# A change to a kernel

A Trainium2 kernel in Tile. Each change is traced through the code before it is run; then its result is given, and at the end why.

## The inputs

From the reference program:

~~~python
D_MODEL = 1024
BATCH = 1
SEQ = 256
DEPTH = 1
GRID_W = 64
CTX_LEN = 256
HEAD_DIM = 64
ATT_HEADS = 8
ATT_KV_HEADS = 2
ATT_GROUPS = ATT_HEADS // ATT_KV_HEADS
ATT_DIM = ATT_HEADS * HEAD_DIM
KV_DIM = ATT_KV_HEADS * HEAD_DIM
WINDOW = 128
BLOCK = 128
ROPE_BASE = 10000.0
ATT_SCALE = HEAD_DIM ** -0.5
NEG_INF = -1e30
RWKV_HEADS = 8
RWKV_DIM = RWKV_HEADS * HEAD_DIM
DECAY_LORA = 64
ICL_LORA = 64
GATE_LORA = 128
GN_EPS = 64e-5
N_EXPERTS = 32
TOP_K = 4
D_EXPERT = D_MODEL
SWIGLU_LIMIT = 7.0
SWIGLU_ALPHA = 1.702
MOE_BLOCK = 128
RMS_EPS = 1e-6
ATT_COLS = ATT_DIM + 2 * KV_DIM
RWKV_SIZES = (RWKV_DIM, RWKV_DIM, RWKV_DIM, DECAY_LORA, DECAY_LORA, ICL_LORA, ICL_LORA, GATE_LORA)
RWKV_COLS = sum(RWKV_SIZES)
RWKV_OFFSETS = tuple(int(o) for o in np.cumsum(RWKV_SIZES)[:-1])
GATE_COLS = 2 * D_MODEL
PROJ_COLS = ATT_COLS + RWKV_COLS + GATE_COLS
F32 = jnp.float32
kernel_name = 'hybrid_gqa_rwkv7_moe_diffusion_layer'
~~~

The reference program's inputs, by name, type and shape:

~~~text
x: float32 [1, 256, 1024]
c: float32 [1, 1024]
ctx: float32 [1, 256, 1024]
c_ctx: float32 [1024]
w_ada: float32 [1, 1024, 6144]
b_ada: float32 [1, 6144]
g_pre_mix: float32 [1, 1024]
g_post_mix: float32 [1, 1024]
g_pre_ffn: float32 [1, 1024]
g_post_ffn: float32 [1, 1024]
w_in: float32 [1, 1024, 4736]
b_in: float32 [1, 4736]
mu_prev: float32 [1, 1920]
mu_next: float32 [1, 1920]
att_sinks: float32 [1, 8]
w0_f: float32 [1, 512]
w0_b: float32 [1, 512]
w2_f: float32 [1, 64, 512]
w2_b: float32 [1, 64, 512]
a0_f: float32 [1, 512]
a0_b: float32 [1, 512]
a2_f: float32 [1, 64, 512]
a2_b: float32 [1, 64, 512]
g2: float32 [1, 128, 512]
k_k: float32 [1, 512]
k_a: float32 [1, 512]
r_k: float32 [1, 8, 64]
ln_x_w: float32 [1, 512]
ln_x_b: float32 [1, 512]
w_up_att: float32 [1, 512, 1024]
w_up_rwkv: float32 [1, 512, 1024]
w_out: float32 [1, 1024, 1024]
w_router: float32 [1, 1024, 32]
b_router: float32 [1, 32]
w_gate_up: float32 [1, 32, 1024, 2048]
b_gate_up: float32 [1, 32, 2048]
w_down: float32 [1, 32, 1024, 1024]
b_down: float32 [1, 32, 1024]
~~~

## The kernel

This version passes the check below. Parts that the changes do not touch are left out, as marked.

~~~python
import math
from contextlib import ExitStack
import concourse.bass as bass
import concourse.tile as tile
from concourse import mybir
from concourse._compat import with_exitstack
F32 = mybir.dt.float32
I32 = mybir.dt.int32
AF = mybir.ActivationFunctionType
ALU = mybir.AluOpType
PSUM = bass.MemoryType.PSUM
AX = mybir.AxisListType
D = 1024
T = 256
NE = 32
HD = 64
ATT_SCALE = HD ** -0.5
GN_EPS = 64e-5
RMS_EPS = 1e-6
LIMIT = 7.0
ALPHA = 1.702
EH = math.exp(-0.5)
SLOT = 64
K0, WL, AL, R0, V0, GL, KA, VA, Q0, G0 = 0, 4, 5, 6, 10, 14, 15, 16, 17, 22
NT_IN = 38
_PC = {}
def _layout():
    o = 0
    for name, n in (("c", 16), ("bada", 16), ("gpre", 8), ("rb", 15), ("mup", 15), ("mun", 15),
                    ("qb", 4), ("kb", 1), ("w0", 8), ("a0", 8), ("kk", 4), ("ka", 4), ("rk", 4),
                    ("lnw", 4), ("lnb", 4), ("gb", 16)):
        _PC[name] = (o, n)
        o += n
    return o
NPC = _layout()
CO = {}
def _clayout():
    o = 0
    for name, n in (("bones", 128), ("cen", 128), ("rot", 128), ("cos", 256), ("sin", 256),
                    ("am0", 128), ("am1", 128), ("sm0", 128), ("sm1", 128), ("scan", 512)):
        CO[name] = (o, n)
        o += n
    o = 2048
    for name, n in (("ident", 128), ("tri", 128), ("one", 2)):
        CO[name] = (o, n)
        o += n
    return o
NCO = _clayout()
@with_exitstack
def kernel_body(ctx: ExitStack, tc: tile.TileContext, A, out, dbg=None, stop=None):
    nc = tc.nc
    PE, V, S, G = nc.tensor, nc.vector, nc.scalar, nc.gpsimd
    dma = nc.sync.dma_start
    def mm(o, lhsT, rhs, start=True, stop=True):
        PE.matmul(o, lhsT, rhs, start=start, stop=stop)
    def show(name, ap):
        if dbg is not None and name in dbg:
            dma(dbg[name], ap)
    psum = ctx.enter_context(tc.tile_pool(name="psum", bufs=1, space=PSUM))
    heap = ctx.enter_context(tc.tile_pool(name="heap", bufs=1))
    work = ctx.enter_context(tc.tile_pool(name="work", bufs=1))
    keep = ctx.enter_context(tc.tile_pool(name="keep", bufs=1))
    dram = ctx.enter_context(tc.tile_pool(name="dram", bufs=1, space=bass.MemoryType.DRAM))
    banks = {"pm": 3, "pf": 2, "pa": 3}
    works = {"wz": 4, "we": 5}
    def view(t, shape, p0=0):
        n = 1
        for d in shape[1:]:
            n *= d
        v = t[p0:p0 + shape[0], 0:n]
        if len(shape) == 3:
            v = v.rearrange("p (a b) -> p a b", b=shape[2])
        elif len(shape) == 4:
            v = v.rearrange("p (a b c) -> p a b c", b=shape[2], c=shape[3])
        return v
    def bank(tag, shape=(128, 512)):
        return view(psum.tile([128, 512], F32, tag=tag, name=tag, bufs=banks[tag]), shape)
    def U(slot, name, shape=(128, 2048)):
        return view(heap.tile([128, 2048], F32, tag="u" + slot, name=name), shape)
    def W(tag, name, shape):
        return view(work.tile([128, 520], F32, tag=tag, name=name, bufs=works[tag]), shape)
    def small(name, n, bufs=2):
        return work.tile([128, n], F32, tag=name, name=name, bufs=bufs)
    cst2 = keep.tile([128, NCO - 2048], F32, name="cst2")
    pc = keep.tile([128, NPC], F32, name="pc")
# ... lines 86 to 99 left out
    def C(name, a=0, b=None):
        o, n = CO[name]
        t = cst
        if o >= 2048:
            t, o = cst2, o - 2048
        return t[:, o + a:o + (n if b is None else b)]
    def P(name, i=0, n=None):
        o, m = _PC[name]
        return pc[:, o + i:o + i + (1 if n is None else n)]
    ident = C("ident")
    silu = keep.tile([128, 8, 2], F32, name="silu")
    cT = keep.tile([128, 8, 32], F32, name="cT")
    G.memset(cT, 0.0)
    cv = P("c", 0, 16).rearrange("p (k r) -> p k r", r=2)
    S.activation(silu, cv, AF.Tanh, scale=0.5)
    V.tensor_scalar(silu, silu, 1.0, 0.5, op0=ALU.add, op1=ALU.mult)
    V.tensor_tensor(cT[:, :, 0:2], silu, cv, op=ALU.mult)
    def rms_scale(src, slot):
        junk = U(slot, "junk", (128, D))
        ss = small("ss", 1, 4)
        S.activation(junk, src, AF.Square, accum_out=ss)
        V.tensor_scalar(ss, ss, 1.0 / D, RMS_EPS, op0=ALU.mult, op1=ALU.add)
        S.activation(ss, ss, AF.Sqrt)
        V.reciprocal(ss, ss)
        return ss
    def mean_scale(ss):
        V.tensor_tensor(ss[:, 0:1], ss[:, 0:1], ss[:, 1:2], op=ALU.add)
        V.tensor_scalar(ss[:, 0:1], ss[:, 0:1], 1.0 / D, RMS_EPS, op0=ALU.mult, op1=ALU.add)
        S.activation(ss[:, 0:1], ss[:, 0:1], AF.Sqrt)
        V.reciprocal(ss[:, 0:1], ss[:, 0:1])
    hTs = [U(f"h{i}", f"hT{i}", (128, 4, 512)) for i in range(2)]
    def hT(k):
        return hTs[k // 4][:, k % 4, :]
    for i in range(4):
        rs = rms_scale(xin[i], "a5")
        V.tensor_scalar(xin[i], xin[i], rs, None, op0=ALU.mult)
# ... lines 136 to 143 left out
    mod = keep.tile([128, 2, 2, 4, 2], F32, name="mod")
# ... lines 145 to 172 left out
    pairs = {}
    def load_in(ti):
        p = ti // 2
        if p not in pairs:
            n = len(pairs)
            pairs[p] = U(("w0", "w1", "t0")[n if n < 3 else (n - 3) % 2], "win", (128, 2, 1024))
            dma(pairs[p], A["win"][p].rearrange("p a k c -> p a (k c)"))
        return pairs[p][:, ti % 2].rearrange("p (k c) -> p k c", c=128)
    def proj(ti, n, tag="pf", ps=None, ks=range(8)):
        w = load_in(ti)
        if ps is None:
            ps = bank(tag, (128, n))
        for k in ks:
            mm(ps, w[:, k, :], hT(k)[:, 0:n], k == 0, k == 7)
        return ps
    for ti in range(0, 6, 2):
# ... lines 189 to 192 left out
    lora = U("a1", "lora", (128, 3, 512))
# ... lines 194 to 199 left out
    if stop == "hT":
        return
    for ti in range(6):
        proj(ti, 512, ps=first[ti], ks=range(4, 8))
    dpc = keep.tile([128, 64], F32, name="dpc")
    c0, bc0, hw0, ha0, hka, oka = (dpc[:, a:b] for a, b in ((0, 15), (15, 30), (30, 38), (38, 46), (46, 50), (50, 54)))
    nkkc, qb8 = dpc[:, 54:58], dpc[:, 58:62]
    V.tensor_tensor(c0, P("mup", 0, 15), P("mun", 0, 15), op=ALU.add)
    V.tensor_scalar(c0, c0, -1.0, 1.0, op0=ALU.mult, op1=ALU.add)
    V.tensor_tensor(bc0, P("rb", 0, 15), c0, op=ALU.mult)
    V.tensor_scalar(hw0, P("w0", 0, 8), 0.5, None, op0=ALU.mult)
    V.tensor_scalar(ha0, P("a0", 0, 8), 0.5, None, op0=ALU.mult)
    V.tensor_scalar(hka, P("ka", 0, 4), 0.5, None, op0=ALU.mult)
    V.tensor_scalar(oka, P("ka", 0, 4), -0.5, 1.0, op0=ALU.mult, op1=ALU.add)
    V.tensor_scalar(nkkc, P("kk", 0, 4), -1.0, None, op0=ALU.mult)
    V.tensor_scalar(qb8, P("qb", 0, 4), ATT_SCALE, None, op0=ALU.mult)
    hgb = keep.tile([128, 16], F32, name="hgb")
    V.tensor_scalar(hgb, P("gb", 0, 16), 0.5, None, op0=ALU.mult)
    sinks = keep.tile([128, 8], F32, name="sinks")
    dma(sinks, A["sinks"].partition_broadcast(128))
    bvr = keep.tile([128, 128], F32, name="bvr")
    dma(bvr, A["bv"].partition_broadcast(128))
    ones = keep.tile([128, 128], F32, name="ones")
    G.memset(ones, 1.0)
    def shifted(ti, n, dst):
        ps = first[ti] if ti < 6 else proj(ti, n)
        ns = n // 256
        zp = W("wz", "zp", (128, 2, 258))
        G.memset(zp[:, 0:ns, 0:258:257], 0.0)
        u = W("wz", "zu", (128, 512))
        psv = ps.rearrange("p (s t) -> p s t", t=256)
        uv = u[:, 0:n].rearrange("p (s t) -> p s t", t=256)
        S.activation(zp[:, 0:ns, 1:257], psv, AF.Identity, bias=P("rb", ti))
        S.activation(uv, psv, AF.Identity, bias=bc0[:, ti:ti + 1], scale=c0[:, ti:ti + 1])
        V.scalar_tensor_tensor(uv, zp[:, 0:ns, 0:256], P("mup", ti), uv, op0=ALU.mult, op1=ALU.add)
        V.scalar_tensor_tensor(dst.rearrange("p (s t) -> p s t", t=256), zp[:, 0:ns, 2:258], P("mun", ti), uv,
                               op0=ALU.mult, op1=ALU.add)
    kf, nkk = U("a3", "kf", (128, 4, 512)), U("a4", "nkk", (128, 4, 512))
    misc = U("a2", "thal", (128, 4, 512))
    th, al, gl = misc[:, 0], misc[:, 1], misc[:, 2, 0:256]
    rks = U("a5", "rks", (128, 2, 4, 256))
    rf, ksum = rks[:, 0], rks[:, 1]
    vf = U("a6", "vf", (128, 4, 512))
    for j in range(4):
        shifted(K0 + j, 512, kf[:, j])
    shifted(WL, 512, th)
    shifted(AL, 512, al)
    for j in range(4):
        sq = W("wz", "sq", (128, 512))
        S.activation(sq, kf[:, j], AF.Square, scale=P("kk", j))
        ps = bank("pm")
        mm(ps, C("bones"), sq)
        S.activation(nkk[:, j], ps, AF.Sqrt)
    S.activation(th, th, AF.Tanh)
    for j in range(4):
        V.tensor_scalar(nkk[:, j], nkk[:, j], 1e-12, None, op0=ALU.max)
        V.reciprocal(nkk[:, j], nkk[:, j])
        V.scalar_tensor_tensor(nkk[:, j], kf[:, j], nkkc[:, j:j + 1], nkk[:, j], op0=ALU.mult, op1=ALU.mult)
    dr_mod = dram.tile([4, 1024], F32, name="drmod")
    ada = {}
    def ada_tile(b, k, slot):
        if k == 0:
            ada[b] = U("q0", "acc")
        acc = ada[b]
        w = U(slot, "wb")
        dma(w, A["wada2"][b, k])
        if k == 0:
            V.tensor_scalar(acc, w, cT[:, k, 0:1], None, op0=ALU.mult)
        else:
            V.scalar_tensor_tensor(acc, w, cT[:, k, 0:1], acc, op0=ALU.mult, op1=ALU.add)
        if k < 7:
            return
        mbg = [W("wz", "mbg", (128, 512)) for _ in range(2)]
        for i in range(2):
            dma(mbg[i], A["mrow"][b, i])
        ps = bank("pa")
        for j in range(4):
            mm(ps[32 * j:32 * j + 32], ones[:, 0:32], acc[:, j * 512:(j + 1) * 512])
        V.tensor_tensor(mbg[0], ps, mbg[0], op=ALU.add)
        V.scalar_tensor_tensor(mbg[0], mbg[0], C("one", b, b + 1), mbg[1], op0=ALU.add, op1=ALU.mult)
        dma(dr_mod[2 * b:2 * b + 2].rearrange("a (h n) -> (a h) n", n=512), mbg[0][0:128:32])
    for k in range(8):
        ada_tile(0, k, ("b0", "b1", "j0", "j1", "x0", "s1")[k % 6])
    LCP = keep.tile([128, 4, 2, 8], F32, name="LCP")
    LCl = keep.tile([64, 2, 8, 8], F32, name="LCl")
    sc0 = [U(f"s{d}", f"sc0{d}", (128, 8, 4, 64)) for d in range(2)]
    bkt0 = [U(f"b{d}", f"bkt0{d}", (128, 8, 4, 64)) for d in range(2)]
    dr_ch = dram.tile([2, 4, 128, 4, 448], F32, name="drch")
    dr_m = [dram.tile([2, 64, 8, 4, 64], F32, name=f"dm{s}") for s in range(2)]
    nfeat = [0]
    def chunks(t):
        return t.rearrange("p (c t) -> p c t", t=64)
    def feat(j, d):
        dp = slice(d * 64, d * 64 + 64)
        o = 1 - d
        i = nfeat[0]
        nfeat[0] += 1
        fac = U(f"j{i % 2}", "fac")
        bk = [view(fac[:, q * 512:(q + 1) * 512], (128, 4, 128)) for q in range(2)]
        a0 = view(fac[:, 1024:1280], (128, 4, 64))
        ax = view(fac[:, 1280:1792], (128, 4, 128))
        ps = bank("pm")
        mm(ps, lora[dp, 0, j * 128:(j + 1) * 128], th[dp])
        tm = U("t0", "tm", (128, 4, 512))
        ld, cb, ti, kfac = (tm[:, q] for q in range(4))
        S.activation(ld, ps, AF.Tanh, scale=0.5, bias=hw0[:, d * 4 + j:d * 4 + j + 1])
        G.tensor_scalar(ld, ld, -0.5 * EH, -0.5 * EH, op0=ALU.mult, op1=ALU.add)
        if d == 0:
            V.tensor_tensor_scan(cb, C("scan"), ld, 0.0, ALU.mult, ALU.add)
        else:
            V.tensor_tensor_scan(cb[:, ::-1], C("scan"), ld[:, ::-1], 0.0, ALU.mult, ALU.add)
        Ee = W("we", "Ee", (128, 8, 65))
        Ei = W("we", "Ei", (128, 8, 64))
        G.memset(Ee[:, :, 64 * d:64 * d + 1], 1.0)
        S.activation(Ee[:, :, o:o + 64], chunks(cb), AF.Exp)
        S.activation(Ei, chunks(cb), AF.Exp, scale=-1.0)
        if d == 0:
            G.tensor_copy(LCP[:, j, 0, 1:8], Ee[:, 0:7, 64])
            G.tensor_copy(LCP[:, j, 0, 0:1], Ee[:, 7:8, 64])
        else:
            G.tensor_copy(LCP[:, j, 1, 0:7], Ee[:, 1:8, 0])
            G.tensor_copy(LCP[:, j, 1, 7:8], Ee[:, 7:8, 0])
        ps = bank("pm")
        mm(ps, lora[dp, 1, j * 128:(j + 1) * 128], al[dp])
        S.activation(ti, ps, AF.Tanh, scale=0.5, bias=ha0[:, d * 4 + j:d * 4 + j + 1])
        S.activation(kfac, ti, AF.Identity, scale=hka[:, j:j + 1], bias=oka[:, j:j + 1])
        G.tensor_tensor(kfac, kfac, kf[:, j], op=ALU.mult)
        if d == 0:
            G.tensor_copy(ksum[:, j], kfac[:, 0:256])
        else:
            G.tensor_tensor(ksum[:, j], ksum[:, j], kfac[:, 0:256], op=ALU.add)
        V.scalar_tensor_tensor(ti, ti, 1.0, nkk[:, j], op0=ALU.add, op1=ALU.mult)
        tiv, kv, nkv = chunks(ti), chunks(kfac), chunks(nkk[:, j])
        Ex = Ee[:, :, d:d + 64]
        for s in range(2):
            cs = slice(4 - 4 * s, 8 - 4 * s)
            V.scalar_tensor_tensor(bk[s][:, :, 0:64], tiv[:, cs], -0.5, Ei[:, cs], op0=ALU.mult, op1=ALU.mult)
            V.tensor_tensor(bk[s][:, :, 64:128], kv[:, cs], Ei[:, cs], op=ALU.mult)
            V.tensor_tensor(a0 if s == 0 else ax[:, :, 0:64], nkv[:, cs], Ex[:, cs], op=ALU.mult)
        V.tensor_tensor(ax[:, :, 64:128], chunks(rf[:, j]), Ee[:, 0:4, o:o + 64], op=ALU.mult)
        xt = U("x0", "xt", (128, 4, 448))
        for par in range(2):
            pr = slice(par * 64, par * 64 + 64)
            h = 2 * j + par
            ps = bank("pm", (128, 4, 64))
            for c in range(4):
                mm(ps[:, c, :], bk[0][pr, c, :], a0[pr, c, :])
            V.tensor_tensor(sc0[d][:, h], ps, C(f"sm{d}", 0, 64).unsqueeze(1).to_broadcast([128, 4, 64]), op=ALU.mult)
            ps = bank("pm", (128, 4, 128))
            for c in range(4):
                mm(ps[:, c, :], bk[1][pr, c, :], ax[pr, c, :])
            V.tensor_tensor(xt[:, :, par * 128:par * 128 + 128], ps,
                            C(f"sm{d}").unsqueeze(1).to_broadcast([128, 4, 128]), op=ALU.mult)
        for s in range(2):
            ps = bank("pm", (128, 4, 128))
            for c in range(4):
                PE.transpose(ps[:, c, :], bk[s][:, c, :], ident)
            if s == 0:
                S.activation(bkt0[d][:, 2 * j:2 * j + 2].rearrange("p h c k -> p c h k"),
                             ps.rearrange("p c (h k) -> p c h k", h=2), AF.Copy)
            else:
                S.activation(xt[:, :, 256:384], ps, AF.Copy)
        dma(dr_m[0][d, :, 2 * j:2 * j + 2], sc0[d][0:64, 2 * j:2 * j + 2])
        for par in range(2):
            dma(dr_m[1][d, :, 2 * j + par], xt[0:64, :, par * 128:par * 128 + 64])
        for par in range(2):
            pr = slice(par * 64, par * 64 + 64)
            lc = LCP[pr, j, d, :].unsqueeze(2)
            G.tensor_tensor(sc0[d][0:64, 2 * j + par], a0[pr], lc[:, 4:8].to_broadcast([64, 4, 64]), op=ALU.mult)
            G.tensor_tensor(xt[0:64, :, par * 128:par * 128 + 64], ax[pr, :, 0:64],
                            lc[:, 0:4].to_broadcast([64, 4, 64]), op=ALU.mult)
        G.tensor_tensor(xt[:, :, 384:448], ax[:, :, 64:128],
                        LCP[:, j, d, 0:4].unsqueeze(2).to_broadcast([128, 4, 64]), op=ALU.mult)
        dma(dr_ch[d, :, :, j].rearrange("c p n -> p c n"), xt)
        if d == 0:
            return
        V.scalar_tensor_tensor(ksum[:, j], rf[:, j], P("rk", j), ksum[:, j], op0=ALU.mult, op1=ALU.mult)
        ps = bank("pm", (128, 256))
        mm(ps, C("bones"), ksum[:, j])
        V.tensor_tensor(ksum[:, j], ps, vf[:, j, 0:256], op=ALU.mult)
    qkv = U("q0", "qkv")
# ... lines 381 to 383 left out
    def rope(raw, dst):
        ps = bank("pf", (128, 256))
        mm(ps, C("rot"), raw)
        t = W("wz", "rt", (128, 256))
        V.tensor_tensor(t, ps, C("sin"), op=ALU.mult)
        G.tensor_tensor(dst, raw, C("cos"), op=ALU.mult)
        V.tensor_tensor(dst, dst, t, op=ALU.add)
    def att_keys():
        ps = proj(KA, 512)
        kraw = W("wz", "kraw", (128, 512))
        S.activation(kraw, ps, AF.Identity, bias=P("kb"))
        rope(kraw[:, 0:256], kT[:, 0:256])
        G.tensor_copy(kT[:, 256:512], kraw[:, 256:512])
    def att_values():
        w = load_in(VA)
        ps = bank("pf", (128, 4, 128))
        for i in range(4):
            for k in range(8):
                mm(ps[:, i, :], hT(k)[:, i * 128:(i + 1) * 128], w[:, k, :], k == 0, k == 7)
        V.tensor_tensor(vt, ps, bvr.unsqueeze(1).to_broadcast([128, 4, 128]), op=ALU.add)
    def att_queries(j):
        ps = proj(Q0 + j, 256)
        qraw = W("wz", "qraw", (128, 256))
        S.activation(qraw, ps, AF.Identity, bias=qb8[:, j:j + 1], scale=ATT_SCALE)
        rope(qraw, qT[:, j, :])
    def gate_low():
        shifted(GL, 256, gl)
        S.activation(gl, gl, AF.Tanh, scale=0.5)
        V.tensor_scalar(gl, gl, 0.5, 0.5, op0=ALU.mult, op1=ALU.add)
    shifted(R0, 256, rf[:, 0])
    shifted(V0, 512, vf[:, 0])
    for i in range(8):
        feat(i // 2, i % 2)
        ada_tile(1, i, "x1")
        j = i // 2 + 1
        if i == 6:
            gate_low()
        elif i == 7:
            att_keys()
            att_values()
            for j in range(4):
                att_queries(j)
        elif i % 2 == 0:
            shifted(R0 + j, 256, rf[:, j])
        else:
            shifted(V0 + j, 512, vf[:, j])
    bonv, ggate = ksum, rf
    for j in range(4):
        ps = bank("pm", (128, 256))
        mm(ps, lora[:, 2, j * 128:(j + 1) * 128], gl)
        S.activation(ggate[:, j, :], ps, AF.Copy)
    for par in range(2):
        G.tensor_copy(LCl[:, :, par:8:2, :].rearrange("p d j c -> p j d c"), LCP[par * 64:par * 64 + 64])
    def token_values(s, slot):
        cb0 = 4 - 4 * s
        xu = U(slot, f"xu{s}", (128, 8, 4, 64))
        for c2 in range(2):
            ps = bank("pm", (128, 4, 128))
            for j in range(4):
                PE.transpose(ps[:, j, :], vf[:, j, (cb0 + 2 * c2) * 64:(cb0 + 2 * c2 + 2) * 64], ident)
            for e in range(2):
                S.activation(xu[64:128, :, 2 * c2 + e, :],
                             ps[e * 64:e * 64 + 64].rearrange("p j (h v) -> p (j h) v", h=2), AF.Copy)
        return xu
    def inverse(s, slots):
        t1 = U(slots[0], "Mu").rearrange("l (m s t) -> l m s t", m=2, t=32)
        t2 = U(slots[1], "Xi").rearrange("l (m s t) -> l m s t", m=2, t=32)
        Mu, Mi, Xi, tp = t1[:, 0], t1[:, 1], t2[:, 0], t2[:, 1]
        Xt = Mi
        dm = dr_m[s]
        for d in range(2):
            for hf in range(2):
                l0 = d * 64 + hf * 32
                h32 = slice(hf * 32, hf * 32 + 32)
                dma((Mu if d == 0 else Mi)[l0:l0 + 32], dm[d, h32, :, :, h32].rearrange("s h c t -> (h c) s t"))
        V.tensor_copy(Mu[64:128], Mi[64:128].rearrange("l s t -> l t s"))
        G.memset(Xi, 0.0)
        G.memset(Xi.rearrange("l s t -> l (s t)")[:, 0:1024:33], 1.0)
        for p in range(31, 0, -1):
            n = 32 - p
            t = tp[:, 0:p, 0:n]
            V.tensor_tensor(t, Mu[:, 0:p, p:p + 1].to_broadcast([128, p, n]),
                            Xi[:, p:p + 1, p:32].to_broadcast([128, p, n]), op=ALU.mult)
            V.tensor_tensor(Xi[:, 0:p, p:32], Xi[:, 0:p, p:32], t, op=ALU.add)
        V.tensor_copy(Xt, Xi.rearrange("l s t -> l t s"))
        dx = dram.tile([2, 128, 32, 32], F32, name=f"dx{s}")
        dma(dx[0], Xi)
        dma(dx[1], Xt)
        return dx
    def join(s, dx, slots):
        Tt = U(slots[0], f"Tt{s}", (128, 32, 64))
        t3 = U(slots[1], "Nt")[0:64].rearrange("l (m s t) -> l m s t", m=2, t=32)
        Nt, Lo = t3[:, 0], t3[:, 1]
        G.memset(Tt[32:64, :, 0:32], 0.0)
        G.memset(Tt[64:96, :, 32:64], 0.0)
        for d in range(2):
            for hf in range(2):
                l0 = d * 64 + hf * 32
                dma(Tt[l0:l0 + 32, :, hf * 32:hf * 32 + 32], dx[d, l0:l0 + 32].rearrange("l s t -> s l t"))
            l0, r0 = d * 64 + d * 32, d * 32
            dma(Nt[r0:r0 + 32], dx[1 - d, l0:l0 + 32].rearrange("l s t -> s l t"))
            dma(Lo[r0:r0 + 32], dr_m[s][d, r0:r0 + 32, :, :, 32 - r0:64 - r0].rearrange("s h c t -> s (h c) t"))
        for q in range(2):
            Z = W("we", "Z", (128, 16, 32))
            ps = bank("pm", (128, 16, 32))
            for i in range(16):
                b = q * 16 + i
                mm(ps[32:64, i, :], Lo[0:32, b, :], Nt[0:32, b, :])
                mm(ps[64:96, i, :], Lo[32:64, b, :], Nt[32:64, b, :])
            V.tensor_copy(Z[32:64], ps[32:64])
            S.activation(Z[64:96], ps[64:96], AF.Copy)
            ps = bank("pm", (128, 16, 32))
            for i in range(16):
                b = q * 16 + i
                mm(ps[0:32, i, :], Z[32:64, i, :], Tt[32:64, b, 32:64])
                mm(ps[96:128, i, :], Z[64:96, i, :], Tt[64:96, b, 0:32])
            V.tensor_copy(Tt[0:32, q * 16:q * 16 + 16, 32:64], ps[0:32])
            S.activation(Tt[96:128, q * 16:q * 16 + 16, 0:32], ps[96:128], AF.Copy)
        return Tt
# ... lines 503 to 506 left out
    def chain_step(s, i, fac, xu, Tt, nxt, first, last):
        cb0 = 4 - 4 * s
        cs = (i, 3 - i)
        x0 = [xu[0:64, :, c, :] for c in cs]
# ... lines 511 to 518 left out
        V.tensor_copy(p1s, p1)
        ex = [None, None]
        if not first and not last:
            for d in range(2):
                ex[d] = W("we", "ex", (64, 8, 64))
                G.tensor_tensor(ex[d], x0[d], LCl[:, d, :, cb0 + cs[d]].unsqueeze(2).to_broadcast([64, 8, 64]),
                                op=ALU.mult)
        if s == 1:
            xs = W("we", "xs", (128, 2, 4, 64))
            for d in range(2):
                for par in range(2):
                    G.tensor_copy(xs[rows[par], d], xu[0:64, par:8:2, cs[d], :])
        u = bank("pm", (128, 8, 64))
# ... lines 532 to 541 left out
        def write():
            tile_n, cols_n = nxt
            for d in range(2):
                dst = tile_n[0:64, :, cols_n[d], :]
                if ex[d] is not None:
                    V.tensor_tensor(dst, xn[rows[d]], ex[d], op=ALU.add)
                elif d == 0:
                    V.tensor_copy(dst, xn[rows[d]])
                else:
                    S.activation(dst, xn[rows[d]], AF.Copy)
        if not last and i != 1:
            write()
        if s == 1:
            yp = bank("pm", (128, 2, 4, 64))
            for d in range(2):
# ... lines 557 to 566 left out
                else:
                    seen.add(c)
                    V.tensor_copy(yv, yp[:, d])
        if not last and i == 1:
            write()
    xu0 = token_values(0, "t0")
    xu1 = token_values(1, "a3")
    dx0 = inverse(0, ("j0", "j1"))
    Tt0 = join(0, dx0, ("j0", "j1"))
    def fac0(i):
        return lambda d, h: (sc0[d][:, h, (i, 3 - i)[d], :], bkt0[d][:, h, (i, 3 - i)[d], :], None, None)
    for i in range(4):
        nxt = (xu0, (i + 1, 2 - i)) if i < 3 else (xu1, (0, 3))
        chain_step(0, i, fac0(i), xu0, Tt0, nxt, i == 0, False)
    dx1 = inverse(1, ("x0", "x1"))
    Tt1 = join(1, dx1, ("x0", "x1"))
    def fac1(ct):
        def f(d, h):
            j, par = divmod(h, 2)
            t = ct[d]
            return (t[:, j, par * 128:par * 128 + 64], t[:, j, 256 + par * 64:320 + par * 64],
                    t[:, j, par * 128 + 64:par * 128 + 128], t[rows[par], j, 384:448])
        return f
    for i in range(4):
        ct = []
        for d in range(2):
            t = U((("j1", "x1"), ("b0", "b1"))[i % 2][d], "ct", (128, 4, 448))
            dma(t, dr_ch[d, (i, 3 - i)[d]])
            ct.append(t)
        chain_step(1, i, fac1(ct), xu1, Tt1, (xu1, (i + 1, 2 - i)), False, i == 3)
    show("yT", yT)
    for j in range(4):
        ps = bank("pm", (128, 256))
# ... lines 600 to 602 left out
        sq = W("we", "gsq", (128, 256))
        V.tensor_tensor(sq, cen, cen, op=ALU.mult)
# ... lines 605 to 676 left out
    dr_x2 = dram.tile([T, D], F32, name="drx2")
# ... lines 678 to 699 left out
        V.scalar_tensor_tensor(hf[i], x2[i], rs, Af, op0=ALU.mult, op1=ALU.mult)
        V.tensor_tensor(hf[i], hf[i], Sf, op=ALU.add)
# ... lines 702 to 706 left out
    wtiles = {}
    def load_weights(e, t0, t1):
        if e >= NE:
            return
        for t in range(t0, t1):
            slot = wring[nw[0] % len(wring)]
            nw[0] += 1
            w = U(slot, "wx", (128, 2, 1024) if t >= 8 else (128, 2048))
            dma(w, A["wgu"][e, t] if t < 8 else A["wdn"][e, t - 8])
            wtiles[e, t] = w
# ... lines 717 to 723 left out
    rt = keep.tile([128, 2, 4, NE], F32, name="rt")
# ... lines 725 to 732 left out
        ps = bank("pm", (128, NE))
# ... lines 734 to 746 left out
        ps = bank("pm", (128, NE))
# ... lines 748 to 752 left out
    ps = bank("pm", (32, NE))
# ... lines 754 to 757 left out
    V.tensor_tensor(lg, lg, mask, op=ALU.mult)
    V.tensor_reduce(gs, lg, AX.X, ALU.add)
    V.reciprocal(gs, gs)
    V.tensor_tensor(gate, lg, gs.unsqueeze(2).to_broadcast([128, 2, NE]), op=ALU.mult)
    cnt = keep.tile([1, NE], I32, name="cnt")
# ... lines 763 to 767 left out
    iota = keep.tile([128, SLOT], F32, name="iota")
    G.iota(iota, pattern=[[1, SLOT]], base=0, channel_multiplier=0, allow_small_or_imprecise_dtypes=True)
# ... lines 770 to 774 left out
    def start_y():
        for i in range(2):
            ps = bank("pf", (32, 128))
            PE.transpose(ps, gate[:, i], ident)
            gT = W("wz", "gT", (32, 128))
            V.tensor_copy(gT, ps)
            for h in range(2):
                ps = bank("pa")
                mm(ps, gT, bdn[:, h * 512:(h + 1) * 512])
                V.tensor_copy(y[:, i, h * 512:(h + 1) * 512], ps)
# ... lines 785 to 798 left out
    def gather(oh, n, dst):
        w = n * SLOT
        per = 512 // w
        for k0 in range(0, 8, per):
            ps = bank("pa", (128, per, w))
            for k in range(per):
                for i in range(2):
                    mm(ps[:, k, :], hf[i][:, (k0 + k) * 128:(k0 + k + 1) * 128], oh[:, i], i == 0, i == 1)
            S.activation(dst[:, k0:k0 + per], ps, AF.Copy)
    def ffn_up(e, wg, xT, W):
# ... lines 809 to 827 left out
        V.tensor_scalar(g, g, LIMIT, None, op0=ALU.min)
        V.tensor_scalar(u, u, LIMIT, -LIMIT, op0=ALU.min, op1=ALU.max)
        sg = W("wz", "sgm", (128, 8, 64))
        S.activation(sg, g, AF.Tanh, scale=0.5 * ALPHA)
        V.scalar_tensor_tensor(sg, sg, 1.0, g, op0=ALU.add, op1=ALU.mult)
        hT = W("wz", "hT", (128, 4, 2, 64))
        V.scalar_tensor_tensor(hT.rearrange("p b h s -> p (b h) s"), u, 1.0, sg, op0=ALU.add, op1=ALU.mult)
        return hT
    def ffn_down(wd, hT, yt, par):
        dn = bank("pa")
        for b in range(4):
# ... lines 839 to 844 left out
        pr = slice(par * 64, par * 64 + 64)
        for n in range(2):
            ro = (n ^ par) * 64
            S.activation(yt[n][pr], dn[ro:ro + 64], AF.Copy, scale=0.5)
    def token_gates(og, cols, rows, W):
        ps = bank("pf", (128, 2, 128))
        for i in range(2):
            PE.transpose(ps[0:rows, i], og[:, i, cols], ident)
        gt = W("wz", "gt", (128, 2, 128))
        S.activation(gt[0:rows], ps[0:rows], AF.Copy)
        return gt
    def combine(og, cols, rows, yt, W):
        gt = token_gates(og, cols, rows, W)
        for i in range(2):
            for n in range(2):
                ps = bank("pa")
                mm(ps, gt[0:rows, i], yt[n][0:rows])
                V.tensor_tensor(y[:, i, n * 512:(n + 1) * 512], ps, y[:, i, n * 512:(n + 1) * 512], op=ALU.add)
    place = {"gus0": 0, "sgm": 0, "y10": 0, "gus1": 1, "hT": 1, "f0": 2, "y11": 2, "x1": 3, "f1": 3, "gt": 3}
    dr_h = dram.tile([2, 128, 512], F32, name="drh")
    def SW(tag, name, shape):
        return view(scr[:, place[name]], shape)
    def spill_up(e, wg, b):
        with tc.If(cvs[e] > b * SLOT):
            if b < 3:
                spill_up(e, wg, b + 1)
            o1, _ = one_hot(e, 1, b * SLOT)
            x1 = SW("", "x1", (128, 8, 64))
            gather(o1, 1, x1)
            hT = ffn_up(e, wg, x1, SW)
            if b > 1:
                dma(dr_h[b - 2], hT.rearrange("p b h s -> p (b h s)"))
    def spill_down(e, wd, b):
        with tc.If(cvs[e] > b * SLOT):
            _, g1 = one_hot(e, 1, b * SLOT)
            hT = SW("", "hT", (128, 4, 2, 64))
            if b > 1:
                dma(hT.rearrange("p b h s -> p (b h s)"), dr_h[b - 2])
            y1 = [SW("", f"y1{n}", (128, 512)) for n in range(2)]
            ffn_down(wd, hT, y1, 0)
            combine(g1, slice(0, 64), 64, y1, SW)
            if b < 3:
                spill_down(e, wd, b + 1)
# ... lines 888 to 897 left out
        par = e % 2
# ... lines 899 to 938 left out
def pack(inputs):
    import numpy as np
    f = np.float32
    g = {k: np.asarray(v) for k, v in inputs.items()}
    def cols(v):
        return np.asarray(v).reshape(-1, 128).T
    o = {}
    o["xc"] = np.concatenate([g["x"][0], g["ctx"][0]], 0)
    qperm = np.concatenate([np.arange(h * 64, h * 64 + 64) for j in range(4) for h in (j, j + 4)])
    rw = 768
    order = [rw + 512 + 128 * j + np.arange(128) for j in range(4)]
    order += [rw + 1536 + np.arange(128), rw + 1664 + np.arange(128)]
    order += [rw + 128 * j + np.arange(128) for j in range(4)]
    order += [rw + 1024 + 128 * j + np.arange(128) for j in range(4)]
    order += [rw + 1792 + np.arange(128)]
    order += [512 + np.arange(128), 640 + np.arange(128)]
    order += [qperm[128 * j:128 * j + 128] for j in range(4)]
    order += [2688 + np.arange(128)]
    order += [2688 + 128 * j + np.arange(128) for j in range(16)]
    order = np.concatenate(order)
    w_in, b_in = g["w_in"][0], g["b_in"][0]
    o["win"] = w_in[:, order].reshape(8, 128, NT_IN // 2, 2, 128).transpose(2, 1, 3, 0, 4)
    bt = b_in[order].reshape(NT_IN, 128).T
    rwt = (order[:15 * 128] - rw)
    parts = {
        "c": np.stack([cols(g["c"][0]), cols(g["c_ctx"])], -1).reshape(128, 16),
        "bada": cols(g["b_ada"][0][:2048]),
        "gpre": cols(g["g_pre_mix"][0]),
        "rb": bt[:, 0:15], "mup": cols(g["mu_prev"][0][rwt]), "mun": cols(g["mu_next"][0][rwt]),
        "qb": bt[:, Q0:Q0 + 4], "kb": bt[:, KA:KA + 1],
        "w0": np.concatenate([cols(g["w0_f"][0]), cols(g["w0_b"][0])], 1),
        "a0": np.concatenate([cols(g["a0_f"][0]), cols(g["a0_b"][0])], 1),
        "kk": cols(g["k_k"][0]), "ka": cols(g["k_a"][0]), "rk": cols(g["r_k"][0].reshape(-1)),
        "lnw": cols(g["ln_x_w"][0]), "lnb": cols(g["ln_x_b"][0]),
        "gb": bt[:, G0:G0 + 16],
    }
# ... lines 975 to 983 left out
    cst = np.zeros((128, NCO), f)
    def put(name, v):
        a, n = CO[name]
        cst[:, a:a + n] = v
# ... lines 988 to 1009 left out
    incl = (i >= 64)[None, :]
    put("sm0", np.where(incl, s64 <= t64, s64 < t64))
    put("sm1", np.where(incl, s64 >= t64, s64 > t64))
    put("tri", i[:, None] < i[None, :])
    put("scan", np.broadcast_to((np.arange(512) % 64 != 0), (128, 512)))
    one = np.zeros((128, 2), f)
    one[[0, 32], 1] = 1.0
    put("one", one)
    o["cst"] = cst
    mr = np.zeros((2, 2, 128, 512), f)
# ... lines 1020 to 1040 left out
def kernel(**inputs):
# ... lines 1042 to 1045 left out
    for name, a in pack(inputs).items():
        arrays[f"in_{name}_dram"] = a
        args[name] = nc.dram_tensor(f"in_{name}_dram", a.shape, mybir.dt.from_np(a.dtype), kind="ExternalInput").ap()
    out = nc.dram_tensor("out_0_dram", (T, D), F32, kind="ExternalOutput").ap()
# ... lines 1050 to 1054 left out
~~~

## The check

Each version is built for the chip and then run in the instruction-level simulator with its race detector on. The run must end, and the outputs must be finite and agree with the reference within bounds. A version can fail by a data race, a semaphore race, a deadlock, NaN or inf, wrong values, a read of memory that it has not written, or a refusal by the build. The simulator fills memory that was never written with NaN and refuses most reads of bytes that still belong to an earlier tile. Tile gives a tile its slot at its first write; tiles of one tag take their slots in the order in which the code first writes them, while other ready work may be reordered; a deadlock over slots is found when the kernel is built.

## Change 1, to the kernel above

~~~diff
--- before.py
+++ after.py
@@ -37,7 +37,7 @@
 def _clayout():
     o = 0
     for name, n in (("bones", 128), ("cen", 128), ("rot", 128), ("cos", 256), ("sin", 256),
-                    ("am0", 128), ("am1", 128), ("sm0", 128), ("sm1", 128), ("scan", 512)):
+                    ("am0", 128), ("am1", 128), ("sm0", 128), ("sm1", 128), ("scan", 256), ("hb", 128)):
         CO[name] = (o, n)
         o += n
     o = 2048
@@ -244,22 +244,26 @@
         shifted(K0 + j, 512, kf[:, j])
     shifted(WL, 512, th)
     shifted(AL, 512, al)
+    ps = bank("pm")
     for j in range(4):
         sq = W("wz", "sq", (128, 512))
         S.activation(sq, kf[:, j], AF.Square, scale=P("kk", j))
+        mm(ps[32 * j:32 * j + 32], C("bones", 0, 128)[:, 0:128:4], sq)
+    nrm = W("wz", "nrm", (128, 512))
+    S.activation(nrm, ps, AF.Sqrt)
+    S.activation(th, th, AF.Tanh)
+    V.tensor_scalar(nrm, nrm, 1e-12, None, op0=ALU.max)
+    for r in range(2):
+        V.reciprocal(nrm[:, r * 256:(r + 1) * 256], nrm[:, r * 256:(r + 1) * 256])
+    for j in range(4):
         ps = bank("pm")
-        mm(ps, C("bones"), sq)
-        S.activation(nkk[:, j], ps, AF.Sqrt)
-    S.activation(th, th, AF.Tanh)
-    for j in range(4):
-        V.tensor_scalar(nkk[:, j], nkk[:, j], 1e-12, None, op0=ALU.max)
-        V.reciprocal(nkk[:, j], nkk[:, j])
-        V.scalar_tensor_tensor(nkk[:, j], kf[:, j], nkkc[:, j:j + 1], nkk[:, j], op0=ALU.mult, op1=ALU.mult)
+        mm(ps, C("hb")[32 * j:32 * j + 32], nrm[32 * j:32 * j + 32])
+        V.scalar_tensor_tensor(nkk[:, j], kf[:, j], nkkc[:, j:j + 1], ps, op0=ALU.mult, op1=ALU.mult)
     dr_mod = dram.tile([4, 1024], F32, name="drmod")
     ada = {}
     def ada_tile(b, k, slot):
         if k == 0:
-            ada[b] = U("q0", "acc")
+            ada[b] = U(("q0", "x0")[b], "acc")
         acc = ada[b]
         w = U(slot, "wb")
         dma(w, A["wada2"][b, k])
@@ -282,6 +286,7 @@
         ada_tile(0, k, ("b0", "b1", "j0", "j1", "x0", "s1")[k % 6])
     LCP = keep.tile([128, 4, 2, 8], F32, name="LCP")
     LCl = keep.tile([64, 2, 8, 8], F32, name="LCl")
+    G.memset(LCP[:, :, :, 0:1], 1.0)
     sc0 = [U(f"s{d}", f"sc0{d}", (128, 8, 4, 64)) for d in range(2)]
     bkt0 = [U(f"b{d}", f"bkt0{d}", (128, 8, 4, 64)) for d in range(2)]
     dr_ch = dram.tile([2, 4, 128, 4, 448], F32, name="drch")
@@ -289,87 +294,79 @@
     nfeat = [0]
     def chunks(t):
         return t.rearrange("p (c t) -> p c t", t=64)
-    def feat(j, d):
+    def feat(s, j, d):
         dp = slice(d * 64, d * 64 + 64)
+        tk = slice(256 - 256 * s, 512 - 256 * s)
         o = 1 - d
         i = nfeat[0]
         nfeat[0] += 1
-        fac = U(f"j{i % 2}", "fac")
-        bk = [view(fac[:, q * 512:(q + 1) * 512], (128, 4, 128)) for q in range(2)]
-        a0 = view(fac[:, 1024:1280], (128, 4, 64))
-        ax = view(fac[:, 1280:1792], (128, 4, 128))
-        ps = bank("pm")
-        mm(ps, lora[dp, 0, j * 128:(j + 1) * 128], th[dp])
-        tm = U("t0", "tm", (128, 4, 512))
-        ld, cb, ti, kfac = (tm[:, q] for q in range(4))
-        S.activation(ld, ps, AF.Tanh, scale=0.5, bias=hw0[:, d * 4 + j:d * 4 + j + 1])
+        buf = U(f"j{i % 2}", "fac")
+        bk = view(buf[:, 0:512], (128, 4, 128))
+        ax = view(buf[:, 512:1024], (128, 4, 64 + 64 * s)) if s else view(buf[:, 512:768], (128, 4, 64))
+        ld, cb, ti, kfac = (buf[:, 1024 + q * 256:1280 + q * 256] for q in range(4))
+        ps = bank("pm", (128, 2, 256))
+        mm(ps[:, 0], lora[dp, 0, j * 128:(j + 1) * 128], th[dp, tk])
+        mm(ps[:, 1], lora[dp, 1, j * 128:(j + 1) * 128], al[dp, tk])
+        S.activation(ld, ps[:, 0], AF.Tanh, scale=0.5, bias=hw0[:, d * 4 + j:d * 4 + j + 1])
+        S.activation(ti, ps[:, 1], AF.Tanh, scale=0.5, bias=ha0[:, d * 4 + j:d * 4 + j + 1])
         G.tensor_scalar(ld, ld, -0.5 * EH, -0.5 * EH, op0=ALU.mult, op1=ALU.add)
         if d == 0:
             V.tensor_tensor_scan(cb, C("scan"), ld, 0.0, ALU.mult, ALU.add)
         else:
             V.tensor_tensor_scan(cb[:, ::-1], C("scan"), ld[:, ::-1], 0.0, ALU.mult, ALU.add)
-        Ee = W("we", "Ee", (128, 8, 65))
-        Ei = W("we", "Ei", (128, 8, 64))
+        E = W("we", "E", (128, 520))
+        Ee, Ei = view(E[:, 0:260], (128, 4, 65)), view(E[:, 260:516], (128, 4, 64))
         G.memset(Ee[:, :, 64 * d:64 * d + 1], 1.0)
         S.activation(Ee[:, :, o:o + 64], chunks(cb), AF.Exp)
         S.activation(Ei, chunks(cb), AF.Exp, scale=-1.0)
-        if d == 0:
-            G.tensor_copy(LCP[:, j, 0, 1:8], Ee[:, 0:7, 64])
-            G.tensor_copy(LCP[:, j, 0, 0:1], Ee[:, 7:8, 64])
-        else:
-            G.tensor_copy(LCP[:, j, 1, 0:7], Ee[:, 1:8, 0])
-            G.tensor_copy(LCP[:, j, 1, 7:8], Ee[:, 7:8, 0])
-        ps = bank("pm")
-        mm(ps, lora[dp, 1, j * 128:(j + 1) * 128], al[dp])
-        S.activation(ti, ps, AF.Tanh, scale=0.5, bias=ha0[:, d * 4 + j:d * 4 + j + 1])
+        n = 4 - s
+        G.tensor_copy(LCP[:, j, d, 4 * s + 1:4 * s + 1 + n], Ee[:, 0:n, 64] if d == 0 else Ee[:, ::-1, 0][:, 0:n])
         S.activation(kfac, ti, AF.Identity, scale=hka[:, j:j + 1], bias=oka[:, j:j + 1])
-        G.tensor_tensor(kfac, kfac, kf[:, j], op=ALU.mult)
-        if d == 0:
-            G.tensor_copy(ksum[:, j], kfac[:, 0:256])
-        else:
-            G.tensor_tensor(ksum[:, j], ksum[:, j], kfac[:, 0:256], op=ALU.add)
-        V.scalar_tensor_tensor(ti, ti, 1.0, nkk[:, j], op0=ALU.add, op1=ALU.mult)
-        tiv, kv, nkv = chunks(ti), chunks(kfac), chunks(nkk[:, j])
+        G.tensor_tensor(kfac, kfac, kf[:, j, tk], op=ALU.mult)
+        if s == 1:
+            if d == 0:
+                G.tensor_copy(ksum[:, j], kfac)
+            else:
+                G.tensor_tensor(ksum[:, j], ksum[:, j], kfac, op=ALU.add)
+        V.scalar_tensor_tensor(ti, ti, 1.0, nkk[:, j, tk], op0=ALU.add, op1=ALU.mult)
         Ex = Ee[:, :, d:d + 64]
-        for s in range(2):
-            cs = slice(4 - 4 * s, 8 - 4 * s)
-            V.scalar_tensor_tensor(bk[s][:, :, 0:64], tiv[:, cs], -0.5, Ei[:, cs], op0=ALU.mult, op1=ALU.mult)
-            V.tensor_tensor(bk[s][:, :, 64:128], kv[:, cs], Ei[:, cs], op=ALU.mult)
-            V.tensor_tensor(a0 if s == 0 else ax[:, :, 0:64], nkv[:, cs], Ex[:, cs], op=ALU.mult)
-        V.tensor_tensor(ax[:, :, 64:128], chunks(rf[:, j]), Ee[:, 0:4, o:o + 64], op=ALU.mult)
-        xt = U("x0", "xt", (128, 4, 448))
+        V.scalar_tensor_tensor(bk[:, :, 0:64], chunks(ti), -0.5, Ei, op0=ALU.mult, op1=ALU.mult)
+        V.tensor_tensor(bk[:, :, 64:128], chunks(kfac), Ei, op=ALU.mult)
+        V.tensor_tensor(ax[:, :, 0:64], chunks(nkk[:, j, tk]), Ex, op=ALU.mult)
+        if s == 1:
+            V.tensor_tensor(ax[:, :, 64:128], chunks(rf[:, j]), Ee[:, :, o:o + 64], op=ALU.mult)
+            xt = U("x0", "xt", (128, 4, 448))
+        w = 64 + 64 * s
         for par in range(2):
             pr = slice(par * 64, par * 64 + 64)
             h = 2 * j + par
-            ps = bank("pm", (128, 4, 64))
+            ps = bank("pm", (128, 4, w))
             for c in range(4):
-                mm(ps[:, c, :], bk[0][pr, c, :], a0[pr, c, :])
-            V.tensor_tensor(sc0[d][:, h], ps, C(f"sm{d}", 0, 64).unsqueeze(1).to_broadcast([128, 4, 64]), op=ALU.mult)
-            ps = bank("pm", (128, 4, 128))
-            for c in range(4):
-                mm(ps[:, c, :], bk[1][pr, c, :], ax[pr, c, :])
-            V.tensor_tensor(xt[:, :, par * 128:par * 128 + 128], ps,
-                            C(f"sm{d}").unsqueeze(1).to_broadcast([128, 4, 128]), op=ALU.mult)
-        for s in range(2):
-            ps = bank("pm", (128, 4, 128))
-            for c in range(4):
-                PE.transpose(ps[:, c, :], bk[s][:, c, :], ident)
-            if s == 0:
-                S.activation(bkt0[d][:, 2 * j:2 * j + 2].rearrange("p h c k -> p c h k"),
-                             ps.rearrange("p c (h k) -> p c h k", h=2), AF.Copy)
-            else:
-                S.activation(xt[:, :, 256:384], ps, AF.Copy)
-        dma(dr_m[0][d, :, 2 * j:2 * j + 2], sc0[d][0:64, 2 * j:2 * j + 2])
-        for par in range(2):
-            dma(dr_m[1][d, :, 2 * j + par], xt[0:64, :, par * 128:par * 128 + 64])
+                mm(ps[:, c, :], bk[pr, c, :], ax[pr, c, :])
+            V.tensor_tensor(sc0[d][:, h] if s == 0 else xt[:, :, par * 128:par * 128 + 128], ps,
+                            C(f"sm{d}", 0, w).unsqueeze(1).to_broadcast([128, 4, w]), op=ALU.mult)
+        ps = bank("pm", (128, 4, 128))
+        for c in range(4):
+            PE.transpose(ps[:, c, :], bk[:, c, :], ident)
+        lc = LCP[:, j, d, 4 * s:4 * s + 4]
+        if d == 1:
+            lc = lc[:, ::-1]
+        lc = lc.unsqueeze(2)
+        if s == 0:
+            S.activation(bkt0[d][:, 2 * j:2 * j + 2].rearrange("p h c k -> p c h k"),
+                         ps.rearrange("p c (h k) -> p c h k", h=2), AF.Copy)
+            dma(dr_m[0][d, :, 2 * j:2 * j + 2], sc0[d][0:64, 2 * j:2 * j + 2])
+            for par in range(2):
+                pr = slice(par * 64, par * 64 + 64)
+                G.tensor_tensor(sc0[d][0:64, 2 * j + par], ax[pr], lc[pr].to_broadcast([64, 4, 64]), op=ALU.mult)
+            return
+        S.activation(xt[:, :, 256:384], ps, AF.Copy)
         for par in range(2):
             pr = slice(par * 64, par * 64 + 64)
-            lc = LCP[pr, j, d, :].unsqueeze(2)
-            G.tensor_tensor(sc0[d][0:64, 2 * j + par], a0[pr], lc[:, 4:8].to_broadcast([64, 4, 64]), op=ALU.mult)
-            G.tensor_tensor(xt[0:64, :, par * 128:par * 128 + 64], ax[pr, :, 0:64],
-                            lc[:, 0:4].to_broadcast([64, 4, 64]), op=ALU.mult)
-        G.tensor_tensor(xt[:, :, 384:448], ax[:, :, 64:128],
-                        LCP[:, j, d, 0:4].unsqueeze(2).to_broadcast([128, 4, 64]), op=ALU.mult)
+            dma(dr_m[1][d, :, 2 * j + par], xt[0:64, :, par * 128:par * 128 + 64])
+            G.tensor_tensor(xt[0:64, :, par * 128:par * 128 + 64], ax[pr, :, 0:64], lc[pr].to_broadcast([64, 4, 64]),
+                            op=ALU.mult)
+        G.tensor_tensor(xt[:, :, 384:448], ax[:, :, 64:128], lc.to_broadcast([128, 4, 64]), op=ALU.mult)
         dma(dr_ch[d, :, :, j].rearrange("c p n -> p c n"), xt)
         if d == 0:
             return
@@ -406,34 +403,41 @@
         qraw = W("wz", "qraw", (128, 256))
         S.activation(qraw, ps, AF.Identity, bias=qb8[:, j:j + 1], scale=ATT_SCALE)
         rope(qraw, qT[:, j, :])
+    def last_state(s):
+        a, b = (5 * s, 5 + 3 * s)
+        for par in range(2):
+            G.tensor_copy(LCl[:, :, par:8:2, a:b].rearrange("p d j c -> p j d c"),
+                          LCP[par * 64:par * 64 + 64, :, :, a:b])
     def gate_low():
         shifted(GL, 256, gl)
         S.activation(gl, gl, AF.Tanh, scale=0.5)
         V.tensor_scalar(gl, gl, 0.5, 0.5, op0=ALU.mult, op1=ALU.add)
-    shifted(R0, 256, rf[:, 0])
-    shifted(V0, 512, vf[:, 0])
     for i in range(8):
-        feat(i // 2, i % 2)
+        feat(0, i // 2, i % 2)
         ada_tile(1, i, "x1")
-        j = i // 2 + 1
-        if i == 6:
+        if i < 4:
+            shifted(V0 + i, 512, vf[:, i])
+        elif i == 4:
+            att_keys()
+        elif i == 5:
+            att_values()
+        else:
+            shifted(R0 + i - 6, 256, rf[:, i - 6])
+    last_state(0)
+    for i in range(8):
+        feat(1, i // 2, i % 2)
+        if i < 4 and i % 2 == 0:
+            shifted(R0 + 2 + i // 2, 256, rf[:, 2 + i // 2])
+        elif i == 3:
             gate_low()
-        elif i == 7:
-            att_keys()
-            att_values()
-            for j in range(4):
-                att_queries(j)
-        elif i % 2 == 0:
-            shifted(R0 + j, 256, rf[:, j])
-        else:
-            shifted(V0 + j, 512, vf[:, j])
+        elif i > 3:
+            att_queries(i - 4)
+    last_state(1)
     bonv, ggate = ksum, rf
     for j in range(4):
         ps = bank("pm", (128, 256))
         mm(ps, lora[:, 2, j * 128:(j + 1) * 128], gl)
         S.activation(ggate[:, j, :], ps, AF.Copy)
-    for par in range(2):
-        G.tensor_copy(LCl[:, :, par:8:2, :].rearrange("p d j c -> p j d c"), LCP[par * 64:par * 64 + 64])
     def token_values(s, slot):
         cb0 = 4 - 4 * s
         xu = U(slot, f"xu{s}", (128, 8, 4, 64))
@@ -521,7 +525,7 @@
         if not first and not last:
             for d in range(2):
                 ex[d] = W("we", "ex", (64, 8, 64))
-                G.tensor_tensor(ex[d], x0[d], LCl[:, d, :, cb0 + cs[d]].unsqueeze(2).to_broadcast([64, 8, 64]),
+                G.tensor_tensor(ex[d], x0[d], LCl[:, d, :, 4 * s + i].unsqueeze(2).to_broadcast([64, 8, 64]),
                                 op=ALU.mult)
         if s == 1:
             xs = W("we", "xs", (128, 2, 4, 64))
@@ -571,15 +575,15 @@
             write()
     xu0 = token_values(0, "t0")
     xu1 = token_values(1, "a3")
-    dx0 = inverse(0, ("j0", "j1"))
-    Tt0 = join(0, dx0, ("j0", "j1"))
+    dx0 = inverse(0, ("z0", "x1"))
+    Tt0 = join(0, dx0, ("z0", "x1"))
     def fac0(i):
         return lambda d, h: (sc0[d][:, h, (i, 3 - i)[d], :], bkt0[d][:, h, (i, 3 - i)[d], :], None, None)
     for i in range(4):
         nxt = (xu0, (i + 1, 2 - i)) if i < 3 else (xu1, (0, 3))
         chain_step(0, i, fac0(i), xu0, Tt0, nxt, i == 0, False)
-    dx1 = inverse(1, ("x0", "x1"))
-    Tt1 = join(1, dx1, ("x0", "x1"))
+    dx1 = inverse(1, ("j0", "j1"))
+    Tt1 = join(1, dx1, ("j0", "j1"))
     def fac1(ct):
         def f(d, h):
             j, par = divmod(h, 2)
@@ -590,7 +594,7 @@
     for i in range(4):
         ct = []
         for d in range(2):
-            t = U((("j1", "x1"), ("b0", "b1"))[i % 2][d], "ct", (128, 4, 448))
+            t = U((("x0", "j1"), ("b0", "b1"))[i % 2][d], "ct", (128, 4, 448))
             dma(t, dr_ch[d, (i, 3 - i)[d]])
             ct.append(t)
         chain_step(1, i, fac1(ct), xu1, Tt1, (xu1, (i + 1, 2 - i)), False, i == 3)
@@ -1011,7 +1015,8 @@
     put("sm0", np.where(incl, s64 <= t64, s64 < t64))
     put("sm1", np.where(incl, s64 >= t64, s64 > t64))
     put("tri", i[:, None] < i[None, :])
-    put("scan", np.broadcast_to((np.arange(512) % 64 != 0), (128, 512)))
+    put("scan", np.broadcast_to((np.arange(256) % 64 != 0), (128, 256)))
+    put("hb", (i[:, None] % 32 == 16 * (i[None, :] // 64)))
     one = np.zeros((128, 2), f)
     one[[0, 32], 1] = 1.0
     put("one", one)
~~~

### Trace

1. The diff, hunk by hunk.
 - `_clayout`: `scan` shrinks to 256, and a new constant `hb` of 128 columns is added.
 - Norm block: one `pm` bank collects four column tiles, `nrm` takes a `wz` slot, and four matmuls with `hb` spread the reciprocals.
 - `ada_tile`: `acc` of b=1 goes to heap tag `x0`.
 - `LCP[..., 0:1]` is memset to 1.
 - `feat(s, j, d)`: one half of the tokens per call, everything in `j0`/`j1`, tag `t0` dropped, `xt` in `x0` only for s=1.
 - `last_state` replaces the `LCl` copy. The main loop becomes two loops of eight, with the order of `shifted`, `att_*` and `gate_low` changed.
 - `chain_step` reads `LCl[:, d, :, 4 * s + i]`.
 - `inverse`/`join` move to tags `z0`,`x1` and `j0`,`j1`, and `ct` to `x0`,`j1`.
 - `pack` puts the narrower `scan` and `hb`.

2. Constants. The columns are 3·128 + 2·256 = 896, plus 4·128 = 1408, plus 256 = 1664, plus 128 = 1792. That stays below 2048, where `cst2` starts. `chunks` of 256 columns give four resets, so `arange(256) % 64 != 0` fits the 256-wide `ld`. Nothing is wrong here.

3. Norms. Does row 32j+m hold the right head? `C("bones", 0, 128)[:, 0:128:4]` takes columns 0,4,...,124, so m=0..15 are columns below 64 and m=16..31 are columns 64 and up. `hb` has `i % 32 == 16 * (col // 64)`: output columns 0..63 take row 32j, and 64..127 take row 32j+16. With block-ones `bones` (its fill is in the left-out lines) that is the head's own norm. The four first matmuls write four different quadrants of one bank, and the Trainium skill's PSUM page says `first_mm` clears only the quadrants written. Operands start at partitions 0, 32, 64 and 96, which are the row-tile positions. The second four use four row tiles, each in its own `pm` tile, so no two row tiles share a live bank. `scalar_tensor_tensor` has one PSUM input only. `nrm` takes the fifth `wz` slot after the matmul that read the first `sq`. The values come out as before.

4. `acc` in `x0`. The earlier `x0` tile is `wb` of b=0, k=4, last read by that tile's accumulate. In the first loop `feat(0, ...)` makes no `xt`, so `acc` lives from i=0 to the matmuls of `ada_tile(1, 7)`, and the first `xt` comes in the second loop. `qkv` in `q0` follows `acc` of b=0, whose last reader is in `ada_tile(0, 7)`. Both chains run forward.

5. `feat` sizes. `bk` 0:512; `ax` 512:1024 for s=1 or 512:768 for s=0; `ld, cb, ti, kfac` at 1024, 1280, 1536, 1792, ending at 2048. `E` uses 260 + 256 = 516 of 520. The two matmuls into `ps[:, 0]` and `ps[:, 1]` each have `start=True` in one bank. The second clears bits but not data, and neither accumulates afterwards, so the values stand.

6. `LCP`. s=0 writes indices 1..4 (n=4), s=1 writes 5..7 (n=3), index 0 is the memset. s=0 reads 0..3, s=1 reads 4..7, all written earlier in program order. For d=1, `Ee[:, ::-1, 0][:, 0:n]` stores in step order and `lc[:, ::-1]` turns back to chunk order. `last_state(0)` copies 0:5 and `last_state(1)` copies 5:8. `4 * s + i` then names step i in both directions.

7. Weight tiles. `load_in` is unchanged: `p = ti // 2`, slot `("w0", "w1", "t0")[n if n < 3 else (n - 3) % 2]`, and a pair stays in the dict for ever. Old order: pairs 3, 5, 4, 6, 7, 8, 9, 10, each finished before the second-next load. New order by hand, with pairs 0,1,2 as n=0,1,2:
 - first loop i=0,1: ti=10,11, pair 5, n=3, `w0`.
 - i=2,3: ti=12,13, pair 6, n=4, `w1`.
 - i=4: `att_keys`, KA=15, pair 7, n=5, `w0`.
 - i=5: `att_values`, VA=16, pair 8, n=6, `w1`.
 - i=6,7: ti=6,7, pair 3, n=7, `w0`.
 - second loop i=0,2: ti=8,9, pair 4, n=8, `w1`.
 - i=3: `gate_low`, GL=14, pair 7, already in `pairs`, so no load: it reads the n=5 tile.
 - i=4: `att_queries(0)`, Q0=17, pair 8, the n=6 tile.
 - i=5,6: ti=18,19, pair 9, n=9, `w0`. i=7: ti=20, pair 10, n=10, `w1`.

8. Can pair 3 get `w0` at i=6? The heap pool has `bufs=1`, so tag `uw0` has one slot. A tile's release depends on all its accessors. Pair 7's accessors include the eight matmuls of `proj(GL)` in the second loop. So the DMA of pair 3 waits for the matmuls of `proj(14)`.

9. Could the scheduler run `proj(14)` ahead? It writes a `pf` bank, and `pf` has 2 slots whose tiles are first written in code order. The `pf` tiles of `shifted(R0, ...)` and `shifted(R0 + 1, ...)` come before GL's, and their first writes are matmuls that read pair 3. So: pair 3 DMA waits for release of pair 7; that waits for `proj(14)`; that waits for its turn in `pf` behind `proj(6)`; that waits for the pair 3 DMA. The cycle closes without regard to timing.

10. Does a second instance exist? Pair 4 (n=8) needs `w1`, held by pair 8 until `proj(17)` at i=4 of the second loop. `proj(17)`'s `pf` tile comes after that of `proj(8)`, which needs pair 4. It is the same shape.

11. Could left-out lines change the numbering? Lines 189 to 192 hold the body of `for ti in range(0, 6, 2)`. If pair 3 were loaded there, pair 7 would be n=6 and pair 4 n=8, again the same slot before `proj(14)`. The conflict does not hang on that line.

12. Remaining places. `inverse(1)` in `j0`,`j1` follows the last `fac` tiles, `ct` in `x0` follows the last `xt`, and `ct` in `j1` follows `Nt`, whose readers are in `join`. `z0` is not named in the printed code, so a space total cannot be formed and its other tenants cannot be judged. The cut lines of `chain_step` are not needed.

13. Weighing. Most of the rewrite closes: norms, decay indices, buffers. The reordered projections keep pair 7 and pair 8 live across loads into their own single slots, and the `pf` order forbids running the late readers early. That holds on every schedule and is met while the kernel is built, before any value or race can show. The forecast is a slot deadlock; the chief uncertainty is the unseen tenant and space of `z0`.

Verdict before the run: it deadlocks (chance of passing: 4 in 100).

### Result

The version deadlocked.

~~~text
DeadlockException: Deadlock detected!
Tile wu2_3212 (needed by I-3216, InstDMACopy from kernel.py::663) is waiting for a slot of tag 'uh0' of pool 'heap' (bufs=1); all of that tag's slots are held by hT0_96.
Tile wu3_3213 (needed by I-3217, InstDMACopy from kernel.py::663) is waiting for a slot of tag 'uh1' of pool 'heap' (bufs=1); all of that tag's slots are held by hT1_97.
Tile wx_3440 (needed by I-3441, InstDMACopy from kernel.py::719) is waiting for a slot of tag 'uc' of pool 'heap' (bufs=1); all of that tag's slots are held by cst_89.
Tile mods0_3331 (needed by I-3333, InstDMACopy from kernel.py::679) is waiting for a slot of tag 'us0' of pool 'heap' (bufs=1); all of that tag's slots are held by sc00_449.
Tile win_883 (needed by I-884, InstDMACopy from kernel.py::179) is waiting for a slot of tag 'uw0' of pool 'heap' (bufs=1); all of that tag's slots are held by win_741.
Tile win_1020 (needed by I-1021, InstDMACopy from kernel.py::179) is waiting for a slot of tag 'uw1' of pool 'heap' (bufs=1); all of that tag's slots are held by win_804.
Tile x2_3345 (needed by I-3346, InstDMACopy from kernel.py::686) is waiting for a slot of tag 'uq0' of pool 'heap' (bufs=1); all of that tag's slots are held by qkv_456.
Tile E_1289 (needed by I-1290, InstMemset from kernel.py::319) is waiting for a slot of tag 'we' of pool 'work' (bufs=5); all of that tag's slots are held by E_1046, E_1096, E_1158, E_1226, E_982.
Tile wx_3434 (needed by I-3435, InstDMACopy from kernel.py::719) is waiting for a slot of tag 'ux1' of pool 'heap' (bufs=1); all of that tag's slots are held by Nt_1603.
If the tiles on a line above must be live at the same time, raise bufs= for their tag or give some of them another tag.
  line 1055, in kernel: with tile.TileContext(nc) as tc:
~~~

## Trying a fix

Steps 7 to 10 found this fault: on uw0, win_883 is pair 3 and its holder win_741 is pair 7; on uw1, win_1020 is pair 4 and win_804 is pair 8. The late readers, `gate_low()` and `att_queries(0)`, must precede those loads.

~~~diff
--- before.py
+++ after.py
@@ -420,6 +420,8 @@
         elif i == 4:
             att_keys()
+            gate_low()
         elif i == 5:
             att_values()
+            att_queries(0)
         else:
             shifted(R0 + i - 6, 256, rf[:, i - 6])
@@ -429,7 +431,5 @@
         if i < 4 and i % 2 == 0:
             shifted(R0 + 2 + i // 2, 256, rf[:, 2 + i // 2])
-        elif i == 3:
-            gate_low()
-        elif i > 3:
+        elif i > 4:
             att_queries(i - 4)
     last_state(1)
~~~

Each pair now has all its tiles that are used projected before its slot is asked for again: 5, 6, 7, 8, 3, 4, 9, 10. `gl` and `qT` are merely written earlier, their inputs are ready, and no slot is added. The remaining risk is what the deadlock hid: unseen tenants of `z0` and `j0`, and the values of the rewritten norms and decays, which follow by hand. Chance of passing: 85 in 100.

The patched version passed the check.

The run confirms that the forecast order gives no slot deadlock and that the rewritten norms and decays hold in simulation; the patched version was not run on a chip. The patch cures the fault for the check by ending each pair's use in time. It gives up only the later placement of `gate_low()` and `att_queries(0)`. Another place to mend is `load_in`, which as printed never loads a pair twice: it could be made to load a pair again once its slot has gone to another. The two hunks were not tested apart.

## Why change 1 failed

The rule that decides the case comes from the stated check: tiles of one tag are first written in code order, so a late reader of a held pair cannot take its `pf` bank ahead of the `pf` tiles that wait for the pair to be freed. The first kernel was protected by its load order 3, 5, 4, 6, 7, 8, 9, 10, with each pair finished before the second-next load.

On a chip. The build stops while the instructions are being ordered, so no program exists and nothing reaches a chip.

The trace in hindsight. Steps 7 to 10 decided it: the message bears out their slots, and with both late readers moved the patched version passes. The `pf` link of step 9 is not printed by the message, but follows from the stated order of first writes. Step 3 is false where it says "`nrm` takes the fifth `wz` slot": `works` gives `wz` 4 slots, so `nrm`, the fifth tile counted from the first `sq`, reuses one. Step 11 rested on left-out lines, but its recount holds: pair 7 at n=6 and pair 4 at n=8 are both `w1`. The doubt about `z0` in steps 12 and 13 is settled for the check, since the patched version leaves those lines alone and passes.

To carry over. When the order of calls changes around a cached loader with rotating single-buffer slots, list each cached item's first and last use, and check that the last use can run before the load that takes its slot. A use that stands later in the code than that load may still run first, but not where it must wait for the load, be it through its data or through an ordered tag that it writes.
